# Two-layer network mixing sparse attention, recurrent branches, pooling and feed-forward blocks

A Trainium2 kernel in Tile, and a series of changes to it. Each change is traced through the code, then its result is given.

The kernel keeps the residual stream x as eight [128, 512] slices in SBUF and runs two layers. Python generators stand for the matmul products and the recurrences, and together and lent interleave their steps. TensorE forms the products of lin_steps in PSUM from split high and low parts of weights and activations. ScalarE and VectorE evacuate and transform the results, GpSimd takes some SBUF elementwise work, and DMAs load weights and park tiles in DRAM. Tiles share slots by tag, and the framework derives the semaphore waits that the data needs from the traced reads and writes, while later and issue_after only shift where work is placed.

## The inputs

The reference program's inputs, by name, type and shape:

~~~text
x: float32 [1, 512, 1024]
positions: int32 [1, 512]
norm_mix: float32 [2, 1024]
w_in: float32 [2, 1024, 8272]
mlstm_conv_w: float32 [2, 4, 1024]
mlstm_conv_b: float32 [2, 1024]
mlstm_i_bias: float32 [2, 4]
mlstm_f_bias: float32 [2, 4]
mlstm_norm: float32 [2, 512]
rglru_conv_w: float32 [2, 4, 512]
rglru_conv_b: float32 [2, 512]
rglru_w_a: float32 [2, 8, 64, 64]
rglru_b_a: float32 [2, 512]
rglru_w_x: float32 [2, 8, 64, 64]
rglru_b_x: float32 [2, 512]
rglru_lambda: float32 [2, 512]
w_branch: float32 [2, 3, 512, 1024]
w_out: float32 [2, 1024, 1024]
norm_ffn: float32 [2, 1024]
ffn_up: float32 [2, 1024, 6144]
ffn_conv_w: float32 [2, 3, 3072]
ffn_conv_b: float32 [2, 3072]
ffn_down: float32 [2, 3072, 1024]
norm_final: float32 [1024]
c_2: float32 [1, 1024]
ada_w_2: float32 [2, 1024, 6144]
ada_b_2: float32 [2, 6144]
norm1_g_2: float32 [2, 1024]
w_in_2: float32 [2, 1024, 4384]
v_down_2: float32 [1, 1024, 32]
mu_shift_2: float32 [2, 1824]
mu_v_2: float32 [1, 32]
w0_2: float32 [2, 512]
w_up_2: float32 [2, 64, 512]
a0_2: float32 [2, 512]
a_up_2: float32 [2, 64, 512]
v0_2: float32 [1, 512]
v_up_2: float32 [1, 32, 512]
g_up_2: float32 [2, 160, 512]
k_k_2: float32 [2, 512]
k_a_2: float32 [2, 512]
r_k_2: float32 [2, 8, 64]
lnx_g_2: float32 [2, 512]
lnx_b_2: float32 [2, 512]
pool_w_2: float32 [2, 4, 128, 128]
pool_scale_2: float32 [2, 512]
proj_a_2: float32 [2, 512, 1024]
proj_b_2: float32 [2, 512, 1024]
w_out_2: float32 [2, 1024, 1024]
norm2_g_2: float32 [2, 1024]
w_gu_2: float32 [2, 1024, 5632]
w_down_2: float32 [2, 2816, 1024]
final_g_2: float32 [1024]
~~~

## The kernel

This version passes the check below. Parts that the changes do not touch are left out, as marked.

~~~python
from contextlib import ExitStack, contextmanager
import ml_dtypes
import numpy as np
import concourse.bass as bass
import concourse.tile as tile
from concourse import mybir
from concourse._compat import with_exitstack
F32 = mybir.dt.float32
BF16 = mybir.dt.bfloat16
F32R = mybir.dt.float32r
I32 = mybir.dt.int32
ACTF = mybir.ActivationFunctionType
ALU = mybir.AluOpType
S = 512
DM = 1024
KD = 8
DEPTH = 2
MB = 4
NH_M = 4
DFF1 = 3072
DFF2 = 2816
UNIT = 1024
EPS_N = 1e-6
EPS_GN = 64e-5
NEG = -1e30
TOPK = 128
RWC = 64
PW = (2, 4, 8, 16)
EXP_HALF = 0.6065306597126334
# ... lines 30 to 35 left out
def _fm(key, kt, mts):
    gm = UNIT // (kt * 128)
    return [(key, g, kt, min(gm, mts - g * gm) * 128) for g in range((mts + gm - 1) // gm)]
# ... lines 39 to 61 left out
UNITS = weight_units()
UIDX = {(k, g): i for i, (k, g, _, _) in enumerate(UNITS)}
VEC = {}
# ... lines 65 to 80 left out
NVEC = _vec_plan()
SMALL = {}
# ... lines 83 to 89 left out
NSMALL = _small_plan()
CST = {}
# ... lines 92 to 103 left out
    def put(n, a):
        b, lo, hi = CST[n]
        cs[b][:, lo:hi] = a
# ... lines 107 to 129 left out
def pack(inp):
    inp = {k: np.asarray(v) for k, v in inp.items()}
    W = {}
# ... lines 133 to 143 left out
    def pv(key, a):
        lo, hi = VEC[key]
        vec[:, lo:hi] = np.ascontiguousarray(a).reshape(hi - lo, 128).T
    small = np.zeros((128, NSMALL), np.float32)
    def psm(key, a, r0=0):
        lo, hi = SMALL[key]
        small[r0:r0 + a.shape[0], lo:lo + a.shape[1]] = a
    for l in range(DEPTH):
        w = inp["w_in"][l]
        def c1(n):
            return w[:, OFF1[n][0]:OFF1[n][1]]
# ... lines 155 to 202 left out
        mu3[:96] = np.tile(mu[1792:1824], 3)
        s3 = np.tile(s3, 3)
# ... lines 205 to 239 left out
        psm(("gv", l), np.tile(inp["g_up_2"][l][128:], (3, 1)))
# ... lines 241 to 264 left out
def kernel_body(ctx: ExitStack, tc: tile.TileContext, aps: dict, out: bass.AP, taps=None, stop=None,
                           start=None):
    nc = tc.nc
    V, A, G, T = nc.vector, nc.scalar, nc.gpsimd, nc.tensor
    taps = taps or {}
    cp = ctx.enter_context(tc.tile_pool(name="cp", bufs=1))
    wp = ctx.enter_context(tc.tile_pool(name="wp", bufs=2))
    sp = ctx.enter_context(tc.tile_pool(name="sp", bufs=4))
    cur = {n: (ctx.enter_context(tc.tile_pool(name="u" + n, bufs=b)), "u") for n, b in (("h", 16), ("v", 4))}
    dp = ctx.enter_context(tc.tile_pool(name="dp", bufs=1, space=bass.MemoryType.DRAM))
    @contextmanager
    def phase(sb, ps):
        with ExitStack() as e:
            new = {k: (e.enter_context(tc.tile_pool(name="u" + k, bufs=n)), "u") for k, n in sb.items()}
            new.update({k: (e.enter_context(tc.tile_pool(name="p" + k, bufs=n, space=bass.MemoryType.PSUM)), "p")
# ... lines 280 to 285 left out
    def first_of(*tags):
        return next(t for t in tags if t in cur)
    def U(name, tag, shape=(128, 512), dt=F32):
        return cur[tag][0].tile(list(shape), dt, name=name, tag="u" + tag)
    def SM(name, n, bufs=4):
        return sp.tile([128, n], F32, name=name, tag=name, bufs=bufs)
    def MX(name, tag="lin", banks=1):
        return cur[tag][0].tile([128, banks * 512], F32, name=name, tag="p" + tag)
    def tap(name, tiles):
        if name in taps:
            o = taps[name]
            for i, t in enumerate(tiles):
                nc.scalar.dma_start(o[i], t.bitcast(F32) if t.dtype == F32R else t)
    def endstage(name):
        if stop == name:
            raise Stop()
    cst = {}
    def load_consts(b):
        if b == 0:
            cst[0] = cp.tile([128, NC0], F32, name="cst0")
            A.dma_start(cst[0], aps["c0"])
            return
        t = cp.tile([128, NC2 + NC3 // 2], F32, name=f"cst{b}", tag="cblk")
# ... lines 309 to 314 left out
    vec = cp.tile([128, NVEC], F32, name="vec")
    x2 = [cp.tile([128, 2, S], F32, name=f"x{k}") for k in range(KD // 2)]
    x = [t[:, i] for t in x2 for i in range(2)]
    sums2 = cp.tile([128, 2 * S], F32, name="sums")
    sums = [sums2[:, i * S:i * S + S] for i in range(2)]
    def pair(dram, i, sl):
        return dram[i * 256:i * 256 + 256, sl].rearrange("(k p) s -> p k s", k=2)
# ... lines 322 to 324 left out
    def C(n, lo=0, hi=None):
        k, a, b = CST[n]
        return cst[k][:, a + lo:(b if hi is None else a + hi)]
    def VC(k, l=0):
        a, b = VEC[k, l]
        return vec[:, a:b]
    ident = C("ident")
    parted = []
    def split(src, nm, tag, scale=1.0, ltag=None):
        H = U(nm + "H", tag, dt=F32R)
        L = U(nm + "L", ltag or tag, dt=F32R)
        if isinstance(scale, float) and scale == 1.0:
            A.copy(H, src)
            i = V.tensor_sub(L, src, H.bitcast(F32))
        else:
            A.activation(H, src, ACTF.Copy if isinstance(scale, float) else ACTF.Identity, bias=0.0, scale=scale)
            i = V.scalar_tensor_tensor(L, src, scale, H.bitcast(F32), op0=ALU.mult, op1=ALU.subtract)
        parted[:] = [i.ins]
        return H, L
    def wunit(key, g, tag=None, sub=None):
# ... lines 345 to 348 left out
        raw = wp.tile([128, UNIT], F32, name="raw", tag="raw", bufs=3)
        if tag:
            hl = [[U("w" + p, tag, dt=F32R) for _ in range(2)] for p in "hl"]
        else:
            hl = [[wp.tile([128, UNIT // 2], F32R, name="w" + p, tag="w" + p, bufs=5) for _ in range(2)] for p in "hl"]
# ... lines 354 to 362 left out
        def part(k, c):
            o = slice(k % kc * n + c.start, k % kc * n + c.stop)
            return [t[:, o] for t in cut[k // kc]]
        return part
    HALVES = (slice(0, S // 2), slice(S // 2, S))
    ALL = slice(0, S)
    later = []
    def run_later(n=None):
        if n and later:
            later[0][0] -= n
        while later and (n is None or later[0][0] <= 0):
            later.pop(0)[1]()
    newest = []
    def behind():
        return tc.issue_after(newest[0])
# ... lines 378 to 381 left out
    def run_soon():
        while soon:
            soon.pop(0)()
# ... lines 385 to 387 left out
    def lin_steps(key, mts, hs, evac, first=0, last=0, tag="lin", fine=0):
        kt = len(hs)
        gm = UNIT // (kt * 128)
        units = {}
        spare = first_of("fm", "f", "e")
        def fetch(m, tag):
            if m // gm not in units:
                units[m // gm] = wunit(key, m // gm, tag, G.tensor_tensor if fine else None)
        def part(m, ps, sl, k):
            wh, wl = units[m // gm](k, slice((m % gm) * 128, (m % gm) * 128 + 128))
            for i, (w_, h_) in enumerate(((wh, hs[k][0]), (wh, hs[k][1]), (wl, hs[k][0]))):
                mm = T.matmul(ps[:, sl], w_, h_[:, sl], start=(k == 0 and i == 0), stop=(k == kt - 1 and i == 2))
            newest[:] = [mm.ins]
            run_later(2 if sl is ALL else 1)
        if first:
            ps = [MX("lnt", t) for t in {"T2": ("T2",) * 3,
                                         "x": ("x", "x", "x", "lin")}[first_of("T2", "x")][:first]]
            for m in range(first):
                fetch(m, spare if m > 1 else None)
                if m and begun:
                    begun.pop()()
            for sl in HALVES:
                for m0 in range(0, first, 2):
                    for k in range(kt):
                        for m in range(m0, min(m0 + 2, first)):
                            part(m, ps[m], sl, k)
                run_later()
            for m in range(first):
                evac(m, ps[m])
                yield True
        for m in range(first, mts - last):
            units = {g: u for g, u in units.items() if g >= m // gm}
            fetch(m, None)
            t = tag if isinstance(tag, str) else tag[m % len(tag)]
            ps = MX("lnt", t, 2)[:, :512] if t == "a2" else MX("lnt", t)
            for k in range(kt):
                part(m, ps, ALL, k)
                if k == 3:
                    run_soon()
                if fine and k % fine == fine - 1 and k < kt - 1:
                    yield False
            evac(m, ps)
            yield True
        for m in range(mts - last, mts):
            fetch(m, spare)
        for sl in HALVES if last else ():
            for m in range(mts - last, mts):
                ps = MX("lnt", tag)
                for k in range(kt):
                    part(m, ps, sl, k)
                evac(m, ps, sl)
                yield True
    def lin_tokens(key, l, hs, evac):
        units = []
        ps = [MX("lnt", t) for t in ("pb", "pb", "lin", "lin")]
        for c in range(4):
            units.append(wunit((key % c, l), 0, "fm" if c > 1 else None, G.tensor_tensor if begun and c < 2 else None))
            if c and begun:
                begun.pop()()
        for a in (0, 2):
            for k in range(KD):
                wh, wl = units[k // 2](k % 2, ALL)
                for t in (a, a + 1):
                    o = slice(t * 128, t * 128 + 128)
                    with tc.issue_after(newest[0]) if newest and a == 0 else ExitStack():
                        for i, (w_, h_) in enumerate(((wh, hs[k][0]), (wh, hs[k][1]), (wl, hs[k][0]))):
                            T.matmul(ps[t], h_[:, o], w_, start=(k == 0 and i == 0), stop=(k == KD - 1 and i == 2))
                    run_later(2)
            run_later()
            for t in (a, a + 1):
                evac(t, ps[t])
    def tm_steps(key, hs, evac, first=0, fine=0):
        pts = []
        def ev(m, ps):
            t = U("vT", "v")
            A.copy(t, ps)
            pts.append(t)
        yield from lin_steps(key, 4, hs, ev, first=first, fine=fine)
        for t in range(4):
            pt = MX("vt")
            for m in range(4):
                T.transpose(pt[:, m * 128:m * 128 + 128], pts[m][:, t * 128:t * 128 + 128], ident)
            evac(t, pt)
            yield
    def rsqrt(v, n, nm, bufs=4):
        y = SM(nm + "y", n, bufs)
        t = SM(nm + "t", n, bufs)
        V.tensor_scalar(y.bitcast(I32), v.bitcast(I32), -0.5, float(0x5F3759DF), op0=ALU.mult, op1=ALU.add)
        for _ in range(3):
            V.tensor_mul(t, y, y)
            V.scalar_tensor_tensor(t, t, -0.5, v, op0=ALU.mult, op1=ALU.mult)
            V.scalar_tensor_tensor(y, t, 1.5, y, op0=ALU.add, op1=ALU.mult)
        return y
    def square(k, sl=ALL, g=None, last=False):
        for acc, sc in ((sums[0], 1.0),) + (((sums[1], g[:, k:k + 1]),) if g is not None else ()):
            if k == 0:
                A.activation(acc[:, sl], x[k][:, sl], ACTF.Square, scale=sc)
                continue
            sq = U("sq", "v")
            A.activation(sq[:, sl], x[k][:, sl], ACTF.Square, scale=sc)
            if not last and (k < 4 or acc is sums[0] and k < 7 and sl is HALVES[1]):
                G.tensor_tensor(acc[:, sl], acc[:, sl], sq[:, sl], op=ALU.add)
            else:
                V.tensor_add(acc[:, sl], acc[:, sl], sq[:, sl])
    def bcast(r, dst, sl):
        dg = U("dg", "v", (128, 256))
        for t in range(2):
            V.tensor_scalar(dg[:, t * 128:(t + 1) * 128], ident, r[:, t:t + 1], None, op0=ALU.mult)
        R = MX("R", first_of("pb", "ch", "nm"))
        T.matmul(R[:, sl], C("ones"), dg, start=True, stop=True)
        A.copy(dst[:, sl], R[:, sl])
    def rms_finish(sl, twice=False):
# ... lines 500 to 519 left out
    def normed(g, shift=None):
        hs = [(U("hH", "h", dt=F32R), U("hL", "h", dt=F32R)) for _ in range(KD)]
        def half(sl):
            for k in range(KD):
                h = U("hn", "v", (128, 256))
                V.scalar_tensor_tensor(h, x[k][:, sl], g[:, k:k + 1], sums[0][:, sl], op0=ALU.mult, op1=ALU.mult)
                H, L = hs[k][0][:, sl], hs[k][1][:, sl]
# ... lines 527 to 551 left out
        def one():
            later.extend([[D1, lambda: next(st[0])], [D2, spread]])
# ... lines 554 to 557 left out
    def gain_shift(name, l):
# ... lines 559 to 568 left out
        return gn, mods[l][:, 0:8]
    def taps_conv(ps, taps_w, bias, nt, tag="v"):
        y = U("cv", tag)
        A.activation(y, ps, ACTF.Identity, bias=bias, scale=taps_w[nt - 1])
# ... lines 573 to 575 left out
    def both(*gens):
        gens = [iter(g_) for g_ in gens]
        while gens:
# ... lines 579 to 581 left out
            yield
    def together(*gens):
        for _ in both(*gens):
            pass
    def lent(gen, n):
        for _ in range(n):
            if next(gen, gen) is gen:
                return
            yield
    def merge(*a, **k):
        for _ in merge_steps(*a, **k):
            pass
    def merge_steps(key_g, key_b, l, hs, ys, merged, tag, ytag, fine=0, done=None, bank="lin"):
        yhl = [split(y, "y", ytag, sc) for y, sc in ys]
        gt = []
# ... lines 597 to 618 left out
    CS = {}
    angles = []
    def rope_tables():
# ... lines 622 to 635 left out
        MAGIC = 12582912.0
        for dst, ph in ((S2, 0.0), (C2, 0.25)):
# ... lines 638 to 640 left out
            V.tensor_scalar(k, k, MAGIC, None, op0=ALU.subtract)
            r = U("rr", "t")
            V.scalar_tensor_tensor(r, k, -parts[0], ang, op0=ALU.mult, op1=ALU.add)
            for p in parts[1:]:
                V.scalar_tensor_tensor(r, k, -p, r, op0=ALU.mult, op1=ALU.add)
            if ph:
                V.tensor_scalar(r, r, float(np.pi / 2), None, op0=ALU.add)
            V.tensor_scalar(r, r, 3.14159, -3.14159, op0=ALU.min, op1=ALU.max)
            angles.append((dst, r))
    def rope_sines():
        for dst, r in angles:
            A.activation(dst, r, ACTF.Sin)
        V.tensor_scalar(CS["s"], CS["s"], C("sgn"), None, op0=ALU.mult)
    def rope(q, n, o, ps=None):
        sw = U("sw", "t")
        for i in range(0, n, 32):
            r = A.dma_start(sw[i:i + 32], q[i ^ 32:(i ^ 32) + 32])
        V.tensor_mul(o[:n], q[:n] if ps is None else ps, CS["c"][:n])
        G.tensor_tensor(sw[:n], sw[:n], CS["s"][:n], op=ALU.mult)
        G.tensor_tensor(o[:n], o[:n], sw[:n], op=ALU.add)
        return r
    turned = []
    def rope_ev(lst, nm, tag):
        def ev(m, ps):
            q = U("rq", "t")
            A.copy(q, ps)
            o = U("ro", "t")
            i = rope(q, 128, o, ps)
            with tc.issue_after(i.ins):
                parts_of_turned()
            turned.append(lambda: lst.append(split(o, nm, tag)))
        return ev
    def parts_of_turned():
        while turned:
            turned.pop(0)()
    def dsa_mask(j, qi, kid, wcol, masks):
        wd = 128 * (j + 1)
        acc = U("sc", "sc")
        for h in range(8):
            e, p = h % 2, h // 2
            ps = MX("is", "pb")
            qe = qi[p][e]
            for i, t in enumerate(kid):
                T.matmul(ps[:, :wd], qe[:, j * 128:j * 128 + 128], t[:, :wd], start=(i == 0), stop=(i == 1))
            rl = U("rl", "rl")
            A.activation(rl[:, :wd], ps[:, :wd], ACTF.Relu, scale=64 ** -0.5 * 8 ** -0.5)
            w_ = wcol[:, j, 4 + h:5 + h]
            if h == 0:
                V.tensor_scalar(acc[:, :wd], rl[:, :wd], w_, None, op0=ALU.mult)
            else:
                V.scalar_tensor_tensor(acc[:, :wd], rl[:, :wd], w_, acc[:, :wd], op0=ALU.mult, op1=ALU.add)
            yield
        V.tensor_add(acc[:, wd - 128:wd], acc[:, wd - 128:wd], C("dmask"))
        for r in range(TOPK // 8):
            m8 = SM("m8", 8)
            V.max(m8, acc[:, :wd])
            V.match_replace(acc[:, :wd], m8, acc[:, :wd], -3e38)
            yield
        V.tensor_scalar(acc[:, :wd], acc[:, :wd], -2e38, NEG, op0=ALU.is_gt, op1=ALU.mult)
        masks[j] = acc[:, :wd]
# ... lines 701 to 731 left out
        def values(p):
            for i in range(j + 1):
                for h in (2 * p, 2 * p + 1):
                    r = slice(64 * (h % 2), 64 * (h % 2) + 64)
                    T.matmul(pv[r, p * 128:p * 128 + 128], v[i][:, h * 64:h * 64 + 64],
                             pts[h][:, i * 128:i * 128 + 128], start=(i == 0), stop=(i == j))
# ... lines 738 to 752 left out
    def dsa(q, k, v, masks, yc):
        for j in range(4):
            while j not in masks:
                yield
            yield from dsa_attend(j, q, k, v, masks[j], yc)
    def mgates(smt, l, out):
        ifb = VC("ifb", l)
        r = slice(64, 68)
        rf = slice(96, 100)
        T1 = sums[0]
        G.memset(T1, 0.0)
        V.tensor_copy(pick[r], ident[r, 64:68])
        af = U("af", "rl")
        A.activation(af[r], smt[rf], ACTF.Abs, bias=ifb[rf], scale=1.0)
        A.activation(af[r], af[r], ACTF.Exp, scale=-1.0)
        yield
        A.activation(af[r], af[r], ACTF.Ln, bias=1.0)
        ls = U("ls", "rl")
        V.tensor_scalar(ls[r], smt[rf], ifb[rf], 0.0, op0=ALU.add, op1=ALU.min)
        yield
        V.tensor_scalar(T1[r], smt[r], ifb[r], None, op0=ALU.add)
        yield
        V.tensor_sub(ls[r], ls[r], af[r])
        yield
        g = af
        V.tensor_tensor_scan(g[r], C("ones")[r, 0:1].to_broadcast([4, S]), ls[r], 0.0, op0=ALU.mult, op1=ALU.add)
        yield
        yield
        m = sums[1]
        V.tensor_tensor_scan(m[r], ls[r], T1[r], 0.0, op0=ALU.add, op1=ALU.max)
        yield
        yield
        V.tensor_sub(ls[r], g[r], m[r])
        V.tensor_sub(T1[r], T1[r], g[r])
        A.activation(T1[rf], m[r], ACTF.Exp, scale=-1.0)
        yield
        Gt = [U("GtH", "t", dt=F32R), U("GtL", "fd", dt=F32R)]
        A.copy(Gt[0][r], ls[r])
        V.tensor_sub(Gt[1][r], ls[r], Gt[0][r].bitcast(F32))
        out.extend([T1, Gt])
        yield
    pick = sp.tile([128, 4], F32R, name="pick", tag="pick", bufs=1)
    def mlstm(T1, Gt, q, k, v, mo, ya):
# ... lines 796 to 802 left out
        for h in range(4):
# ... lines 804 to 811 left out
            P = []
            for i in range(4):
                D = U("D", "t")
# ... lines 815 to 911 left out
        def gates(c):
            def ev(m, ps):
                gs[c][m] = glu(c, m, ps)
            lin_fm((names[0] % c, l), chunks[c], hs, ev, first=4 if c == order[0] else 0)
# ... lines 916 to 930 left out
    def add1(m, ps, sl=ALL):
        return V.tensor_add(x[m][:, sl], x[m][:, sl], ps[:, sl])
    def finishing(mts, upd, name, l):
        one, other = norm_halves(name, l)
        def f(m, ps, sl=ALL):
            i = upd(m, ps, sl)
            settled[:] = [i.ins]
            with tc.issue_after(i.ins):
                for k in range(max(m - 1, 0), mts if m == mts - 1 else m):
                    square(k, sl, VC("nfin") if (name, l) == ("mix2", 0) else None, name == "final")
            if m == mts - 1:
                (one if sl is HALVES[0] else other)()
        return f
    xd = dp.tile([8, 128, 512], F32, name="xd")
    def mix1(l):
# ... lines 946 to 1015 left out
        def ev_qk(m, ps):
            y = taps_conv(ps, [cw[:, t * 8 + m:t * 8 + m + 1] for t in range(4)], cb[:, m:m + 1], 4)
            s = x[m]
            A.activation(s, y, ACTF.Tanh, scale=0.5)
            V.scalar_tensor_tensor(s, s, 1.0, y, op0=ALU.add, op1=ALU.mult)
            qk.append(s)
# ... lines 1022 to 1026 left out
        def ev_mo(m, ps):
            t = U("mo", "fm")
            A.activation(t, ps, ACTF.Tanh, scale=0.5)
            mo.append(t)
        def beside():
            QK = lin_steps(("qk", l), 8, hs, ev_qk, fine=1)
            MV = tm_steps(("mv", l), hs, ev_mv, fine=1)
            MO = lin_steps(("mo", l), 4, hs, ev_mo, fine=1)
            for g_ in (QK, MV, MO):
                yield from g_
        gated = []
        def gates():
            while 3 not in masks:
                yield
            yield from mgates(smt, l, gated)
        dense = beside()
        later.append([18, parts_of_turned])
        for _ in lent(dense, 6):
            pass
        together(dsa(q, k, v, masks, yc), fill, gates(), dense)
        del q, k, v, qi, kid
        tap(f"yc{l}", yc)
        rcw, rcb = VC("rcw", l), VC("rcb", l)
        ya, xc, gl = [], [], []
        def ev_rx(m, ps):
            xc.append(taps_conv(ps, [rcw[:, t * 4 + m:t * 4 + m + 1] for t in range(4)], rcb[:, m:m + 1], 4, "fd"))
# ... lines 1053 to 1055 left out
        def beside():
            yield from lin_steps(("rx", l), 4, hs, ev_rx, fine=2)
            yield from lin_steps(("rg", l), 4, hs, ev_rg, fine=2)
            yield from merge_steps("g2", "br2", l, hs, [(y, 1.0) for y in yc], merged, "fd", "fd", 2, None,
                                   ("lin", "pv", "lin", "a2"))
        merged = [None] * 8
        fill = beside()
        together(mlstm(*gated, qk[:4], qk[4:], mv, mo, ya), lent(fill, 42))
        tap(f"ya{l}", ya)
        endstage(f"mix{l}")
        mnh = SM("mnh", 4, 1)
        with tc.issue_after(settled[0]):
            V.tensor_scalar(mnh, VC("mn", l), 0.5, None, op0=ALU.mult)
        together(rglru(l, xc, gl), fill)
# ... lines 1070 to 1078 left out
        def halve(m):
            mhl.append(split(merged[m], "m", "fd", 0.5))
# ... lines 1081 to 1099 left out
    def final_norm(g):
        def half(sl):
            for k in range(KD):
                A.activation(x[k][:, sl], x[k][:, sl], ACTF.Copy, scale=g[:, k:k + 1])
                E = G if sl is HALVES[0] or k % 3 == 2 else V
# ... lines 1105 to 1108 left out
    mods = [cp.tile([128, 48], F32, name=f"mod{l}") for l in range(DEPTH)]
    gains = [cp.tile([128, 16], F32, name=f"gain{l}") for l in range(DEPTH)]
# ... lines 1111 to 1120 left out
    def ada_part(after):
        if not csilu:
            ada_begin()
        l, g = ada_todo.pop(0)
        sm = SM("adah", 2)
        with tc.issue_after(after):
            for i, t in enumerate(csilu):
                w = U("adaw", "ada")
                nc.sync.dma_start(w, aps["ada"][l, g, :, i * 512:i * 512 + 512])
                V.tensor_tensor_reduce(out=w, in0=w, in1=t, scale=1.0, scalar=0.0, op0=ALU.mult, op1=ALU.add,
                                       accum_out=sm[:, i:i + 1])
            V.scalar_tensor_tensor(mods[l][:, g:g + 1], sm[:, 0:1], sm[:, 1:2], VC("adab", l)[:, g:g + 1], op0=ALU.add,
                                   op1=ALU.add)
            if g == 47:
                for i, n in enumerate(("n1", "n2")):
                    sc = mods[l][:, (8, 32)[i]:(16, 40)[i]]
                    V.scalar_tensor_tensor(gains[l][:, 8 * i:8 * i + 8], sc, 1.0, VC(n, l), op0=ALU.add, op1=ALU.mult)
    def small(nm, l, tag):
        t = U("sm_" + nm, tag)
        lo = SMALL[nm, l][0]
        nc.sync.dma_start(t, aps["small"][:, lo:lo + 512])
        return t
    vfd = dp.tile([4, 128, 512], F32, name="vfd")
    def upd(md, o):
        def f(m, ps, sl=ALL):
            return V.scalar_tensor_tensor(x[m][:, sl], ps[:, sl], md[:, o + m:o + m + 1], x[m][:, sl], op0=ALU.mult,
                                          op1=ALU.add)
        return f
    def mix2(l):
        md = mods[l]
        hs = ready.pop()
        fused = l == 0
        vf, y = x[:4], x[4:]
        mu = VC("mu", l)
        om = SM("om", 15, 1)
        hb = SM("h2b", 13, 1)
        with tc.issue_after(settled[0]):
            V.tensor_scalar(om, mu, -1.0, 1.0, op0=ALU.mult, op1=ALU.add)
            for i, n in enumerate(("w0", "a0", "v0")):
                V.tensor_scalar(hb[:, 4 * i:4 * i + 4], VC(n, l), 0.5, None, op0=ALU.mult)
        def shift(y_, ps, c):
            A.activation(y_, ps, ACTF.Identity, bias=0.0, scale=om[:, c:c + 1])
            V.scalar_tensor_tensor(y_[:, 1:], ps[:, :S - 1], mu[:, c:c + 1], y_[:, 1:], op0=ALU.mult, op1=ALU.add)
        def shift_ev(lst, c0, nm, tag):
            def ev(m, ps):
                lst.append(U(nm, tag))
                shift(lst[m], ps, c0 + m)
            return ev
        ss, rr, kf = [], [], []
        wsm = {}
        def smalls():
            wsm.update({n: small(n, l, "f") for n in ("wa2", "gv")})
        begun.append(smalls)
        lin_fm(("2s", l), 3, hs, shift_ev(ss, 12, "ss", "f"), first=3)
        A.activation(ss[0][0:64], ss[0][0:64], ACTF.Tanh)
        for i in (1, 2):
            n = 128 if i == 1 else 96
            A.activation(ss[i][:n], ss[i][:n], ACTF.Tanh, scale=0.5)
            V.tensor_scalar(ss[i][:n], ss[i][:n], 0.5, 0.5, op0=ALU.mult, op1=ALU.add)
        rows = {"wup": ("wa2", 0, 64), "aup": ("wa2", 64, 128), "vup": ("gv", 96, 128)}
        def lora(nm, src, i, tag="T2"):
            ps = MX("lo", tag)
            n, lo, hi = rows[nm]
            T.matmul(ps, wsm[n][lo:hi, i * 128:i * 128 + 128], src[lo:hi], start=True, stop=True)
            return ps
        for k in range(KD):
            if fused:
                V.scalar_tensor_tensor(x[k], x[k], VC("nfin")[:, k:k + 1], sums[1], op0=ALU.mult, op1=ALU.mult)
            nc.sync.dma_start(xd[k], x[k])
        rw = Rwkv(l, ss, rr, kf, vf, y, lora, hb)
        def preps(p):
            while len(kf) <= p:
                yield
            yield from rw.prep(p)
            while len(rr) <= p:
                yield
            rw.prep_r(p)
        def kr():
            banks = ("lin", "lin", "T2")
            yield from lin_steps(("2k", l), 4, hs, shift_ev(kf, 4, "kf", "f"), tag=banks, fine=2)
            yield from lin_steps(("2r", l), 4, hs, shift_ev(rr, 0, "rr", "f"), tag=banks, fine=2)
        together(kr(), *[preps(p) for p in range(4)])
        def ev_vf(m, ps):
            t = U("vs", "v")
            A.activation(vf[m], ps, ACTF.Identity, bias=0.0, scale=om[:, 8 + m:9 + m])
            A.activation(t, ps, ACTF.Identity, bias=0.0, scale=mu[:, 8 + m:9 + m])
            G.tensor_tensor(vf[m][:, 1:], vf[m][:, 1:], t[:, :S - 1], op=ALU.add)
            rw.values(m)
        pwt = small("pw", l, "f")
        yb, pooled = [], []
        def ev_p(g, ps):
            z = U("yb2", "f")
            A.copy(z, ps)
            yb.append(z)
            later.append([20, lambda: pool(g)])
        def pool(g):
            win, z = PW[g], yb[g]
            cs = U("cs", "v")
            V.tensor_tensor_scan(cs, C("ones")[:, 0:1].to_broadcast([128, S]), z, 0.0, op0=ALU.mult, op1=ALU.add)
            d = U("d", "v")
            V.tensor_mul(d[:, :win], cs[:, :win], C("invc", g * 16, g * 16 + win))
            V.tensor_sub(d[:, win:], cs[:, win:], cs[:, :S - win])
            V.tensor_sub(d[:, :win], d[:, :win], z[:, :win])
            V.scalar_tensor_tensor(d[:, win:], d[:, win:], 1.0 / win, z[:, win:], op0=ALU.mult, op1=ALU.subtract)
            def project():
                p2 = MX("p2")
                T.matmul(p2, pwt[:, g * 128:g * 128 + 128], d, start=True, stop=True)
                A.copy(z, p2)
                pooled.append(z)
            later.insert(0, [14, project])
        merged = [None] * 8
        psc = VC("ps", l)
        gt1 = []
        def ev_g1(m, ps):
            gt1.append(U("gt1", "bk%d" % (m // 4)))
            A.activation(gt1[m], ps, ACTF.Tanh, scale=0.5)
        def ev_b1(m, ps):
            merged[m] = U("mg", "f")
            V.scalar_tensor_tensor(merged[m], gt1[m], 1.0, ps, op0=ALU.add, op1=ALU.mult)
        def beside():
            yield from lin_steps(("2v", l), 4, hs, ev_vf, tag=("lin", "T2"), fine=2)
            yield from lin_steps(("2p", l), 4, hs, ev_p, fine=2)
            for n, st in enumerate(lin_steps(("2g1", l), 8, hs, ev_g1, fine=2)):
                yield
                if n % 2 and len(yhl1) < len(pooled) and n >= 22:
                    i = len(yhl1)
                    yhl1.append(split(pooled[i], "y", "f", psc[:, i:i + 1]))
        def tails():
            for _ in range(4):
                yield
            rw.tail()
        yhl1 = []
        fill = beside()
        for _ in lent(fill, 4):
            pass
        together(rw.invert(), lent(fill, 27))
        for m in range(4):
            later.insert(m, [8, lambda m=m: rw.bonus(m)])
        rw.begin()
        NQ = S // (2 * RWC)
        together(rw.ready(0), lent(fill, 5))
        for Q in range(NQ - 1):
            together(tails(), rw.chain(Q), rw.ready(Q + 1), lent(fill, 9))
        for _ in fill:
            pass
        run_later()
        while len(yhl1) < 4:
            i = len(yhl1)
            yhl1.append(split(pooled[i], "y", "f", psc[:, i:i + 1]))
        wg, sg = split(small("g0", l, "f"), "g", "f"), split(ss[1], "s", "f")
        wt, st = U("wt", "f", dt=F32R), U("st", "f", dt=F32R)
        for t, src, lo in ((wt, wsm["gv"], slice(32, 64)), (st, ss[2], slice(64, 96))):
            A.copy(t[0:96], src[0:96])
            V.tensor_sub(t[lo], src[lo], t[lo].bitcast(F32))
        together(tails(), rw.chain(NQ - 1), lin_steps(("2pr1", l), 8, yhl1, ev_b1, fine=2))
        gt0 = []
        def ev_g0(m, ps):
            gt0.append(U("gt0", "f"))
            A.activation(gt0[m], ps, ACTF.Tanh, scale=0.5)
        def gate():
            for p in range(4):
                yield
                gp = MX("gp", "ch")
                o = slice(p * 128, p * 128 + 128)
                for i, (w_, s_) in enumerate(((wg[0], sg[0]), (wg[0], sg[1]), (wg[1], sg[0]), (wt[0:96], st[0:96]))):
                    T.matmul(gp, w_[:, o], s_, start=(i == 0), stop=(i == 3))
                V.scalar_tensor_tensor(y[p], y[p], VC("lb", l)[:, p:p + 1], gp, op0=ALU.add, op1=ALU.mult)
                yhl.append(split(y[p], "y", "f"))
        yhl = []
        together(lin_steps(("2g0", l), 8, hs, ev_g0, fine=4), gate())
        tap(f"2ya{l}", y)
        endstage(f"2mix{l}")
        for k in range(KD):
            nc.sync.dma_start(x[k], xd[k])
        def ev_b0(m, ps):
            t = U("mt", "f")
            i = V.scalar_tensor_tensor(t, gt0[m], 1.0, ps, op0=ALU.add, op1=ALU.mult)
            G.tensor_tensor(merged[m], merged[m], t, op=ALU.add)
            if m:
                with tc.issue_after(i.ins):
                    halve(m - 1)
        mhl = []
        def halve(m):
            mhl.append(split(merged[m], "m", "bk%d" % (m // 4), 0.5, "ar"))
        lin_fm(("2pr0", l), 8, yhl, ev_b0, tag="T2")
        halve(7)
        lin_fm(("2out", l), 8, mhl, finishing(8, upd(md, 16), "ffn2", l), last=4)
        tap(f"2xm{l}", x)
        endstage(f"2xm{l}")
    def ffn2(l):
        md = mods[l]
        hs = ready.pop()
        def glu(c, m, ps):
            y = U("sg", "y")
# ... lines 1315 to 1321 left out
    def c4(t):
        return t.rearrange("p (c t) -> p c t", c=4)
    def msk(n, hi=128):
        return C(n)[:hi].unsqueeze(1).to_broadcast([hi, 4, CST[n][2] - CST[n][1]])
    class Rwkv:
        NC = S // RWC
        def __init__(self, l, ss, rr, kf, vf, y, lora, hb):
            self.l, self.ss, self.rr, self.kf, self.vf, self.y, self.lora, self.hb = l, ss, rr, kf, vf, y, lora, hb
            self.AR, self.BK, self.W, self.k2 = {}, {}, {}, {}
            self.ka = SM("ka", 8, 2)
            with tc.issue_after(settled[0]):
                V.tensor_scalar(self.ka[:, 0:4], VC("ka", l), 0.5, None, op0=ALU.mult)
                V.tensor_scalar(self.ka[:, 4:8], VC("ka", l), -0.5, 1.0, op0=ALU.mult, op1=ALU.add)
            self.eb = hb[:, 12:13]
            G.memset(self.eb, -0.5 * EXP_HALF)
            self.wc = SM("wc", self.NC * 4, 2).rearrange("p (c q) -> p c q", c=self.NC)
            self.AH, self.BKT, self.tails, self.sq, self.rn = {}, {}, [], [], []
            self.st = None
        def prep(self, p):
            l, ss, kf, lora, hb, NC = self.l, self.ss, self.kf, self.lora, self.hb, self.NC
            ps, ps2 = lora("wup", ss[0], p), lora("aup", ss[0], p)
            lw = U("lw", "f")
            A.activation(lw, ps, ACTF.Tanh, bias=hb[:, p:p + 1], scale=0.5)
            a = U("a", "f")
            A.activation(a, ps2, ACTF.Tanh, bias=hb[:, 4 + p:5 + p], scale=0.5)
            A.activation(lw, lw, ACTF.Identity, bias=self.eb, scale=-0.5 * EXP_HALF)
            Lc = U("Lc", "f")
            V.tensor_tensor_scan(Lc, C("cs"), lw, 0.0, op0=ALU.mult, op1=ALU.add)
            yield
            kcol = VC("kk", l)[:, p:p + 1]
            sq = U("ksq", "f")
            self.sq.append(A.activation(sq, kf[p], ACTF.Square, scale=kcol).ins)
            yield
            if p % 2 == 0:
                self.n2 = MX("n2", "ch")
            n2 = self.n2
            for t in range(4):
                T.matmul(n2[:, 8 * (p % 2) + 2 * t:8 * (p % 2) + 2 * t + 2], sq[:, t * 128:t * 128 + 128], C("hsel"),
                         start=True, stop=True)
            if p % 2:
                nv = SM("knv", 16, 2)
                V.tensor_scalar(nv, n2[:, 0:16], 1e-24, None, op0=ALU.max)
                self.rn.append(rsqrt(nv, 16, "kn", 2))
            while len(self.rn) <= p // 2:
                yield
            rn = self.rn[p // 2][:, 8 * (p % 2):8 * (p % 2) + 8]
            for _ in range(3):
                yield
            rb = U("rnb", "f", (128, 8, 64))
            with tc.issue_after(self.sq[-1]):
                A.copy(rb, rn.unsqueeze(2).to_broadcast([128, 8, 64]))
            yield
            yield
            Rn = MX("Rn", "ch")
            for t in range(4):
                T.transpose(Rn[:, t * 128:t * 128 + 128], rb[:, 2 * t:2 * t + 2].rearrange("p h d -> p (h d)"), ident)
            kk = U("kkn", "f")
            V.scalar_tensor_tensor(kk, kf[p], kcol, Rn, op0=ALU.mult, op1=ALU.mult)
            k2 = U("k2", "f")
            A.activation(k2, a, ACTF.Identity, bias=self.ka[:, 4 + p:5 + p], scale=self.ka[:, p:p + 1])
            V.tensor_mul(k2, k2, kf[p])
            W = U("W", "f")
            A.activation(W, Lc, ACTF.Exp)
            A.activation(Lc, Lc, ACTF.Exp, scale=-1.0)
            Wi = Lc
            V.scalar_tensor_tensor(a, a, 1.0, kk, op0=ALU.add, op1=ALU.mult)
            A.copy(self.wc[:, :, p], W.rearrange("p (c t) -> p c t", c=NC)[:, :, RWC - 1])
            yield
            for q in range(2):
                hs_ = slice(q * 256, q * 256 + 256)
                bk = U("bk", "bk%d" % q, (128, 4, 2, 64))
                for h in range(2):
                    r = slice(64 * h, 64 * h + 64)
                    V.scalar_tensor_tensor(bk[r, :, h], c4(a[r, hs_]), 0.5, c4(Wi[r, hs_]), op0=ALU.mult, op1=ALU.mult)
                    V.tensor_mul(bk[r, :, 1 - h], c4(k2[r, hs_]), c4(Wi[r, hs_]))
                ar = U("ar", "ar", (128, 4, 2, 64))
                V.tensor_mul(ar[:, :, 0, 1:], c4(W[:, hs_])[:, :, :RWC - 1], c4(kk[:, hs_])[:, :, 1:])
                A.copy(ar[:, :, 0, 0], c4(kk[:, hs_])[:, :, 0])
                self.BK[2 * p + q] = bk
                self.AR[2 * p + q] = ar
            self.W[p] = W
            self.k2[p] = k2
        def prep_r(self, p):
            rr = self.rr[p]
            for q in range(2):
                hs_ = slice(q * 256, q * 256 + 256)
                V.tensor_mul(self.AR[2 * p + q][:, :, 1], c4(self.W[p][:, hs_]), c4(rr[:, hs_]))
            V.scalar_tensor_tensor(rr, rr, VC("rk", self.l)[:, p:p + 1], self.k2[p], op0=ALU.mult, op1=ALU.mult)
        def values(self, p):
            vf, y = self.vf, self.y
            if self.l:
                nc.sync.dma_start(y[p], vfd[p])
                ps = self.lora("vup", self.ss[2], p, tag="ch")
                sv = U("sv", "f")
                A.activation(sv, ps, ACTF.Tanh, bias=self.hb[:, 8 + p:9 + p], scale=0.5)
                G.tensor_tensor(y[p], y[p], vf[p], op=ALU.subtract)
                V.scalar_tensor_tensor(sv, sv, 1.0, y[p], op0=ALU.add, op1=ALU.mult)
                V.scalar_tensor_tensor(vf[p], sv, 0.5, vf[p], op0=ALU.mult, op1=ALU.add)
            else:
                nc.sync.dma_start(vfd[p], vf[p])
        def bonus(self, p):
            bp = MX("bp")
            T.matmul(bp, C("bones"), self.rr[p], start=True, stop=True)
            V.tensor_mul(self.y[p], self.vf[p], bp)
        def begin(self):
            self.states = [t.rearrange("p (i q v) -> p i q v", i=2, q=4)[:, i] for t in sums for i in range(2)]
        def invert(self):
            AR, BK, NC = self.AR, self.BK, self.NC
# ... lines 1430 to 1462 left out
        def ready(self, Q):
            BK = self.BK
            tn = U("tn", "f", (128, 16, 32))
            X = U("X", "f", (128, 16, 32))
            px = MX("px", "T2").rearrange("p (q c) -> p q c", q=16)
            four = [(e, slice(64 * h, 64 * h + 32), slice(64 * h + 32, 64 * h + 64), self.AH[2 * Q + e, h])
                    for e in range(2) for h in range(2)]
            for n, (i, up, lo, ah) in enumerate(four):
                c = 2 * Q + i
                for e, r in enumerate((up, lo)):
                    cp_ = (A.copy, V.tensor_copy, G.tensor_copy)[(2 * n + e) % 3] if Q else V.tensor_copy
                    cp_(ah[r, :, 32 * e:32 * e + 32].rearrange("s p t -> s t p"), self.inv[r, :, 4 * c:4 * c + 4])
            yield
            for i, up, lo, ah in four:
                V.transpose(tn[up, 4 * i:4 * i + 4], ah[up, :, 0:32])
            yield
            for p in range(4):
                for i, up, lo, ah in four:
                    T.matmul(px[lo, 4 * i + p], ah[up, p, 32:64], tn[up, 4 * i + p], start=True, stop=True)
            A.copy(X[32:64, 0:8], px[32:64, 0:8])
            A.copy(X[96:128, 0:8], px[96:128, 0:8])
            yield
            for e in range(2):
                c = 2 * Q + e
                bt = c4(MX("bt", "T2"))
                for p in range(4):
                    T.transpose(bt[:, p], BK[2 * p + c // 4][:, c % 4].rearrange("p s t -> p (s t)"), ident)
                bkt = U("bkt", "f", (128, 4, 128))
                A.copy(bkt, bt)
                for p in range(4):
                    self.BKT[p, c] = bkt[:, p]
                yield
            p2 = MX("p2", "T2").rearrange("p (q c) -> p q c", q=16)
            for p in range(4):
                for i, up, lo, ah in four:
                    T.matmul(p2[up, 4 * i + p], X[lo, 4 * i + p], ah[lo, p, 32:64], start=True, stop=True)
            for i, up, lo, ah in four:
                A.activation(ah[up, :, 32:64], p2[up, 4 * i:4 * i + 4], ACTF.Copy, scale=-1.0)
            yield
        def chain(self, Q):
            AR, AH, BKT, wc, vf, y, NC = self.AR, self.AH, self.BKT, self.wc, self.vf, self.y, self.NC
            half = [slice(64 * h, 64 * h + 64) for h in range(2)]
            def pv4(t):
                return t[:, :256].rearrange("p (q v) -> p q v", q=4)
# ... lines 1507 to 1520 left out
            R = MX("R1", "ch").rearrange("p (e q v) -> p e q v", e=2, q=4)
# ... lines 1522 to 1529 left out
            for e in range(2):
# ... lines 1531 to 1534 left out
                if st is not None:
                    R = pv4(MX("R", "ch"))
# ... lines 1537 to 1596 left out
            def tail():
                yt = MX("ytt", "ch")
                for p in range(4):
                    T.transpose(yt[:, p * 128:p * 128 + 128], yn[:, 2 * p:2 * p + 2].rearrange("p h v -> p (h v)"), ident)
                for p in range(4):
                    yy = y[p][:, Q * 128:Q * 128 + 128]
                    V.scalar_tensor_tensor(yy, yt[:, p * 128:p * 128 + 128], VC("lg", self.l)[:, p:p + 1], yy,
                                           op0=ALU.mult, op1=ALU.add)
# ... lines 1605 to 1610 left out
        def tail(self):
            while self.tails:
                self.tails.pop(0)()
# ... lines 1614 to 1659 left out
def kernel(**inputs):
# ... lines 1661 to 1665 left out
    for name, a in pack(inputs).items():
        arrays[f"in_{name}_dram"] = a
        aps[name] = nc.dram_tensor(f"in_{name}_dram", a.shape, mybir.dt.from_np(a.dtype), kind="ExternalInput").ap()
    out = nc.dram_tensor("out_0_dram", (DM, S), F32, kind="ExternalOutput").ap()
# ... lines 1670 to 1674 left out
~~~

## The check

Each version is built for the chip and then run in the instruction-level simulator with its race detector on. The run must end, and the outputs must be finite and agree with the reference within bounds. A version can fail by a data race (a PSUM bank conflict among them), a semaphore race, a deadlock, NaN or inf, wrong values, a read of memory that it has not written, or a refusal by the build. The simulator fills memory that was never written with NaN and refuses most reads of bytes that still belong to an earlier tile. Tile gives a tile its slot at its first write; tiles of one tag take their slots in the order in which the code first writes them, while other ready work may be reordered; a deadlock over slots is found when the kernel is built.

## Change 1, to the kernel above

~~~diff
--- before.py
+++ after.py
@@ -469,9 +469,9 @@
                 T.transpose(pt[:, m * 128:m * 128 + 128], pts[m][:, t * 128:t * 128 + 128], ident)
             evac(t, pt)
             yield
-    def rsqrt(v, n, nm, bufs=4):
-        y = SM(nm + "y", n, bufs)
-        t = SM(nm + "t", n, bufs)
+    def rsqrt(v, n, nm):
+        y = SM(nm + "y", n)
+        t = SM(nm + "t", n)
         V.tensor_scalar(y.bitcast(I32), v.bitcast(I32), -0.5, float(0x5F3759DF), op0=ALU.mult, op1=ALU.add)
         for _ in range(3):
             V.tensor_mul(t, y, y)
@@ -659,20 +659,14 @@
         G.tensor_tensor(sw[:n], sw[:n], CS["s"][:n], op=ALU.mult)
         G.tensor_tensor(o[:n], o[:n], sw[:n], op=ALU.add)
         return r
-    turned = []
     def rope_ev(lst, nm, tag):
         def ev(m, ps):
             q = U("rq", "t")
             A.copy(q, ps)
             o = U("ro", "t")
-            i = rope(q, 128, o, ps)
-            with tc.issue_after(i.ins):
-                parts_of_turned()
-            turned.append(lambda: lst.append(split(o, nm, tag)))
+            rope(q, 128, o, ps)
+            lst.append(split(o, nm, tag))
         return ev
-    def parts_of_turned():
-        while turned:
-            turned.pop(0)()
     def dsa_mask(j, qi, kid, wcol, masks):
         wd = 128 * (j + 1)
         acc = U("sc", "sc")
@@ -1040,7 +1034,6 @@
                 yield
             yield from mgates(smt, l, gated)
         dense = beside()
-        later.append([18, parts_of_turned])
         for _ in lent(dense, 6):
             pass
         together(dsa(q, k, v, masks, yc), fill, gates(), dense)
@@ -1153,7 +1146,7 @@
         vf, y = x[:4], x[4:]
         mu = VC("mu", l)
         om = SM("om", 15, 1)
-        hb = SM("h2b", 13, 1)
+        hb = SM("h2b", 12, 1)
         with tc.issue_after(settled[0]):
             V.tensor_scalar(om, mu, -1.0, 1.0, op0=ALU.mult, op1=ALU.add)
             for i, n in enumerate(("w0", "a0", "v0")):
@@ -1332,7 +1325,7 @@
             with tc.issue_after(settled[0]):
                 V.tensor_scalar(self.ka[:, 0:4], VC("ka", l), 0.5, None, op0=ALU.mult)
                 V.tensor_scalar(self.ka[:, 4:8], VC("ka", l), -0.5, 1.0, op0=ALU.mult, op1=ALU.add)
-            self.eb = hb[:, 12:13]
+            self.eb = SM("eb", 1, 2)
             G.memset(self.eb, -0.5 * EXP_HALF)
             self.wc = SM("wc", self.NC * 4, 2).rearrange("p (c q) -> p c q", c=self.NC)
             self.AH, self.BKT, self.tails, self.sq, self.rn = {}, {}, [], [], []
@@ -1342,11 +1335,11 @@
             ps, ps2 = lora("wup", ss[0], p), lora("aup", ss[0], p)
             lw = U("lw", "f")
             A.activation(lw, ps, ACTF.Tanh, bias=hb[:, p:p + 1], scale=0.5)
+            G.tensor_scalar(lw, lw, -0.5 * EXP_HALF, -0.5 * EXP_HALF, op0=ALU.mult, op1=ALU.add)
+            Lc = U("Lc", "f")
+            V.tensor_tensor_scan(Lc, C("cs"), lw, 0.0, op0=ALU.mult, op1=ALU.add)
             a = U("a", "f")
             A.activation(a, ps2, ACTF.Tanh, bias=hb[:, 4 + p:5 + p], scale=0.5)
-            A.activation(lw, lw, ACTF.Identity, bias=self.eb, scale=-0.5 * EXP_HALF)
-            Lc = U("Lc", "f")
-            V.tensor_tensor_scan(Lc, C("cs"), lw, 0.0, op0=ALU.mult, op1=ALU.add)
             yield
             kcol = VC("kk", l)[:, p:p + 1]
             sq = U("ksq", "f")
@@ -1359,9 +1352,9 @@
                 T.matmul(n2[:, 8 * (p % 2) + 2 * t:8 * (p % 2) + 2 * t + 2], sq[:, t * 128:t * 128 + 128], C("hsel"),
                          start=True, stop=True)
             if p % 2:
-                nv = SM("knv", 16, 2)
+                nv = SM("knv", 16)
                 V.tensor_scalar(nv, n2[:, 0:16], 1e-24, None, op0=ALU.max)
-                self.rn.append(rsqrt(nv, 16, "kn", 2))
+                self.rn.append(rsqrt(nv, 16, "kn"))
             while len(self.rn) <= p // 2:
                 yield
             rn = self.rn[p // 2][:, 8 * (p % 2):8 * (p % 2) + 8]
~~~

The change splits each rope result at once instead of through turned, moves the affine step on lw to GpSimd ahead of a, gives self.eb its own tile, and uses default buffer counts in rsqrt. Two things are to be checked: whether the "t" slots for rq, sw and ro still free in order, and whether the first writes of lw, Lc and a can each get an "f" slot.

In ev the first writes on "t" are rq by `A.copy(q, ps)`, sw by the DMAs in rope, and ro by `V.tensor_mul(o[:n], ...)`. The DMAs read rq, GpSimd reads sw, and split reads ro last. All of these are traced before the next ev begins, so one ev holds at most three "t" tiles open and no reader needs a later one. The kernel above held a fourth, the previous ro, until the next rope. lst now gets its entry inside ev, so nothing is left for parts_of_turned.

In prep lw is written, GpSimd scales it in place in SBUF, and the scan into Lc is its last reader. Only then is a written. The three tiles need two slots at a time, lw with Lc and then Lc with a, where the order lw, a, Lc needs three. Lc's scan reads lw and the constant cs, and a's Tanh reads ps2 and hb, so neither waits on the other's data.

The multiply and add give the same affine value. hb is read up to column 11 of 12, and BK, AR, W and k2 are stored under keys of p.

Verdict: it passes the check.

Result: the version passed the check.

## Change 2, to the kernel above

~~~diff
--- before.py
+++ after.py
@@ -1141,6 +1141,7 @@
         nc.sync.dma_start(t, aps["small"][:, lo:lo + 512])
         return t
     vfd = dp.tile([4, 128, 512], F32, name="vfd")
+    gd = dp.tile([4, 128, 512], F32, name="gd")
     def upd(md, o):
         def f(m, ps, sl=ALL):
             return V.scalar_tensor_tensor(x[m][:, sl], ps[:, sl], md[:, o + m:o + m + 1], x[m][:, sl], op0=ALU.mult,
@@ -1195,17 +1196,18 @@
             while len(rr) <= p:
                 yield
             rw.prep_r(p)
-        def kr():
-            banks = ("lin", "lin", "T2")
-            yield from lin_steps(("2k", l), 4, hs, shift_ev(kf, 4, "kf", "f"), tag=banks, fine=2)
-            yield from lin_steps(("2r", l), 4, hs, shift_ev(rr, 0, "rr", "f"), tag=banks, fine=2)
-        together(kr(), *[preps(p) for p in range(4)])
         def ev_vf(m, ps):
             t = U("vs", "v")
             A.activation(vf[m], ps, ACTF.Identity, bias=0.0, scale=om[:, 8 + m:9 + m])
             A.activation(t, ps, ACTF.Identity, bias=0.0, scale=mu[:, 8 + m:9 + m])
             G.tensor_tensor(vf[m][:, 1:], vf[m][:, 1:], t[:, :S - 1], op=ALU.add)
             rw.values(m)
+        def kr():
+            banks = ("lin", "lin", "T2")
+            yield from lin_steps(("2k", l), 4, hs, shift_ev(kf, 4, "kf", "f"), tag=banks, fine=2)
+            yield from lin_steps(("2v", l), 4, hs, ev_vf, tag=banks, fine=2)
+            yield from lin_steps(("2r", l), 4, hs, shift_ev(rr, 0, "rr", "f"), tag=banks, fine=2)
+        together(kr(), *[preps(p) for p in range(4)])
         pwt = small("pw", l, "f")
         yb, pooled = [], []
         def ev_p(g, ps):
@@ -1238,8 +1240,8 @@
             merged[m] = U("mg", "f")
             V.scalar_tensor_tensor(merged[m], gt1[m], 1.0, ps, op0=ALU.add, op1=ALU.mult)
         def beside():
-            yield from lin_steps(("2v", l), 4, hs, ev_vf, tag=("lin", "T2"), fine=2)
-            yield from lin_steps(("2p", l), 4, hs, ev_p, fine=2)
+            yield from lin_steps(("2p", l), 4, hs, ev_p, tag=("lin", "T2"), fine=2)
+            yield from lent(G0, 16)
             for n, st in enumerate(lin_steps(("2g1", l), 8, hs, ev_g1, fine=2)):
                 yield
                 if n % 2 and len(yhl1) < len(pooled) and n >= 22:
@@ -1249,6 +1251,13 @@
             for _ in range(4):
                 yield
             rw.tail()
+        gt0 = [None] * 8
+        def ev_g0(m, ps):
+            gt0[m] = U("gt0", "v" if m < 4 else "f")
+            A.activation(gt0[m], ps, ACTF.Tanh, scale=0.5)
+            if m < 4:
+                nc.sync.dma_start(gd[m], gt0[m])
+        G0 = lin_steps(("2g0", l), 8, hs, ev_g0, fine=2)
         yhl1 = []
         fill = beside()
         for _ in lent(fill, 4):
@@ -1273,10 +1282,6 @@
             A.copy(t[0:96], src[0:96])
             V.tensor_sub(t[lo], src[lo], t[lo].bitcast(F32))
         together(tails(), rw.chain(NQ - 1), lin_steps(("2pr1", l), 8, yhl1, ev_b1, fine=2))
-        gt0 = []
-        def ev_g0(m, ps):
-            gt0.append(U("gt0", "f"))
-            A.activation(gt0[m], ps, ACTF.Tanh, scale=0.5)
         def gate():
             for p in range(4):
                 yield
@@ -1287,7 +1292,10 @@
                 V.scalar_tensor_tensor(y[p], y[p], VC("lb", l)[:, p:p + 1], gp, op0=ALU.add, op1=ALU.mult)
                 yhl.append(split(y[p], "y", "f"))
         yhl = []
-        together(lin_steps(("2g0", l), 8, hs, ev_g0, fine=4), gate())
+        for m in range(4):
+            gt0[m] = U("gt0", "f")
+            nc.sync.dma_start(gt0[m], gd[m])
+        together(G0, gate())
         tap(f"2ya{l}", y)
         endstage(f"2mix{l}")
         for k in range(KD):
~~~

The change moves "2v" into kr, lends sixteen steps of "2g0" to beside, parks its first four results in DRAM tile gd, and reloads them into "f" tiles before G0 finishes. Two things are to be checked: whether those sixteen steps issue all four stores to gd before the reloads, and whether the "v" slots of early gt0 tiles free in order among vs, cs and d.

With kt 8 and fine=2, lin_steps yields after k = 1, 3 and 5 and after evac, four steps per product. `lent(G0, 16)` thus runs ev_g0 for m = 0 to 3, each with `nc.sync.dma_start(gd[m], gt0[m])`. beside has 16 + 16 + 32 = 64 steps. 4, 27, 5 and three times 9 are lent, and `for _ in fill:` takes the last, before the loads. Each load follows its store in the trace and waits for its completion, the order that the Trainium skill's page "DMA: Bandwidth & Descriptors" requires. G0 resumes at m = 4 and fills gt0[4] to gt0[7] by index. "2g1" keeps steps 33 to 64.

Tag "v" has 4 slots. vs is read by one G.tensor_tensor in the same ev_vf, and an early gt0 only by its own store. cs is read within pool. d stays open until project, which pool inserts at index 0 of later, ahead of every remaining pool entry. One d is therefore open at a time, with at most its cs and one vs or gt0 beside it: three slots of four. In layer 1 rw.values, now called from kr, also takes a "ch" bank and an "f" tile sv, and both are last read within that call. The reloads take their "f" slots where the kernel above writes its own gt0 tiles, so eight gt0 and eight yhl tiles stand before "2pr0" as they do there.

Verdict: it passes the check.

Result: the version passed the check.

## Change 3, to the kernel above

~~~diff
--- before.py
+++ after.py
@@ -1342,30 +1342,25 @@
             ps, ps2 = lora("wup", ss[0], p), lora("aup", ss[0], p)
             lw = U("lw", "f")
             A.activation(lw, ps, ACTF.Tanh, bias=hb[:, p:p + 1], scale=0.5)
+            G.tensor_scalar(lw, lw, -0.5 * EXP_HALF, -0.5 * EXP_HALF, op0=ALU.mult, op1=ALU.add)
+            Lc = U("Lc", "f")
+            V.tensor_tensor_scan(Lc, C("cs"), lw, 0.0, op0=ALU.mult, op1=ALU.add)
             a = U("a", "f")
             A.activation(a, ps2, ACTF.Tanh, bias=hb[:, 4 + p:5 + p], scale=0.5)
-            A.activation(lw, lw, ACTF.Identity, bias=self.eb, scale=-0.5 * EXP_HALF)
-            Lc = U("Lc", "f")
-            V.tensor_tensor_scan(Lc, C("cs"), lw, 0.0, op0=ALU.mult, op1=ALU.add)
             yield
             kcol = VC("kk", l)[:, p:p + 1]
             sq = U("ksq", "f")
             self.sq.append(A.activation(sq, kf[p], ACTF.Square, scale=kcol).ins)
             yield
-            if p % 2 == 0:
-                self.n2 = MX("n2", "ch")
-            n2 = self.n2
+            n2 = MX("n2", "ch")
             for t in range(4):
-                T.matmul(n2[:, 8 * (p % 2) + 2 * t:8 * (p % 2) + 2 * t + 2], sq[:, t * 128:t * 128 + 128], C("hsel"),
-                         start=True, stop=True)
-            if p % 2:
-                nv = SM("knv", 16, 2)
-                V.tensor_scalar(nv, n2[:, 0:16], 1e-24, None, op0=ALU.max)
-                self.rn.append(rsqrt(nv, 16, "kn", 2))
-            while len(self.rn) <= p // 2:
+                T.matmul(n2[:, 2 * t:2 * t + 2], sq[:, t * 128:t * 128 + 128], C("hsel"), start=True, stop=True)
+            nv = SM("knv", 8)
+            V.tensor_scalar(nv, n2[:, 0:8], 1e-24, None, op0=ALU.max)
+            rn = rsqrt(nv, 8, "kn")
+            for _ in range(3):
                 yield
-            rn = self.rn[p // 2][:, 8 * (p % 2):8 * (p % 2) + 8]
-            for _ in range(3):
+            while len(self.sq) < min(p + 2, 4):
                 yield
             rb = U("rnb", "f", (128, 8, 64))
             with tc.issue_after(self.sq[-1]):
~~~

The change computes n2, knv and rsqrt separately for each p, makes prep wait until the next p's Square is issued, and moves the affine step on lw to GpSimd. Two things are to be checked: whether the loop on len(self.sq) ends and rb's copy can follow that Square without a cycle over "f" slots, and whether each n2 gets and frees a "ch" bank alongside Rn.

Each prep appends its Square to self.sq before it reaches `while len(self.sq) < min(p + 2, 4)`. For p = 0, 1 and 2 the loop needs the Square of p + 1, whose prep loops only on kf[p + 1] before it, and kr appends that tile without waiting for a prep. For p = 3 its own Square makes four, so every loop ends. `self.sq[-1]` names a Square already traced, whose ksq comes before rb in the "f" order, the same direction as the issue_after edge. ksq is freed by four n2 matmuls that take no "f" tile, so its slot comes free without waiting for rb.

n2 is read only by `V.tensor_scalar(nv, n2[:, 0:8], ...)`, with no yield after its matmuls, and Rn only by the line that writes kk, also without a yield. Neither is open when another asks for a "ch" bank. The four start=True matmuls write columns 0 to 7 once each, and the Trainium skill's page "PSUM — Partial Sum Buffer" says that such a start clears bits, not data. knv, kny and knt have four slots, one per p.

Verdict: it passes the check.

Result: the version passed the check.

## Change 4, on top of change 1

~~~diff
--- before.py
+++ after.py
@@ -418,8 +418,7 @@
         for m in range(first, mts - last):
             units = {g: u for g, u in units.items() if g >= m // gm}
             fetch(m, None)
-            t = tag if isinstance(tag, str) else tag[m % len(tag)]
-            ps = MX("lnt", t, 2)[:, :512] if t == "a2" else MX("lnt", t)
+            ps = MX("lnt", tag if isinstance(tag, str) else tag[m % len(tag)])
             for k in range(kt):
                 part(m, ps, ALL, k)
                 if k == 3:
@@ -1335,11 +1334,11 @@
             ps, ps2 = lora("wup", ss[0], p), lora("aup", ss[0], p)
             lw = U("lw", "f")
             A.activation(lw, ps, ACTF.Tanh, bias=hb[:, p:p + 1], scale=0.5)
-            G.tensor_scalar(lw, lw, -0.5 * EXP_HALF, -0.5 * EXP_HALF, op0=ALU.mult, op1=ALU.add)
+            a = U("a", "f")
+            A.activation(a, ps2, ACTF.Tanh, bias=hb[:, 4 + p:5 + p], scale=0.5)
+            A.activation(lw, lw, ACTF.Identity, bias=self.eb, scale=-0.5 * EXP_HALF)
             Lc = U("Lc", "f")
             V.tensor_tensor_scan(Lc, C("cs"), lw, 0.0, op0=ALU.mult, op1=ALU.add)
-            a = U("a", "f")
-            A.activation(a, ps2, ACTF.Tanh, bias=hb[:, 4 + p:5 + p], scale=0.5)
             yield
             kcol = VC("kk", l)[:, p:p + 1]
             sq = U("ksq", "f")
~~~

The change drops the two-bank case for tag "a2" in lin_steps, and returns the affine step on lw to ScalarE with bias self.eb, after a. Two things are to be checked: whether a one-bank lnt tile can share tag "a2" with that tag's other tiles, and whether self.eb holds -0.5 * EXP_HALF at every prep's read.

mix1 passes `("lin", "pv", "lin", "a2")`, and `tag[m % len(tag)]` picks "a2" where m % 4 is 3. The matmuls write `ps[:, sl]` with sl = ALL, 512 fp32 columns or 2 KiB, which is one bank. evac received those same 512 columns from the two-bank form. The slots of a tag have the size of its largest tile, so a one-bank lnt still takes one whole slot, in the same place of the tag's order. The first place holds.

In the version it starts from, `self.eb = SM("eb", 1, 2)` and `G.memset(self.eb, -0.5 * EXP_HALF)` stand in `__init__`, and `rw = Rwkv(...)` precedes `together(kr(), ...)`. Every `bias=self.eb` read is traced after the memset, so ScalarE waits for GpSimd's write. The tag has two slots for DEPTH = 2 layers, and the tile stays until its last traced reader.

The Trainium skill's page "ScalarE: Activation LUTs" gives func(scale * in + bias), the value that GpSimd's multiply and add produced. Lc's scan reads lw after it, a's Tanh needs ps2, hb and its slot, and the "f" order lw, a, Lc is the one with which the kernel above passes.

Verdict: it passes the check.

Result: the version passed the check.
